# A change to a kernel

A Trainium2 kernel in Tile for eight cores. Each change is traced through the code before it is run; then its result is given, and at the end why.

## The inputs

From the reference program:

~~~python
D_MODEL = 1024
BATCH = 1
SEQ = 256
DEPTH = 2
N_EVEN = (DEPTH + 1) // 2
N_ODD = DEPTH // 2
EPS = 1e-6
ROPE_THETA = 500000.0
Q_BLOCK = 128
MOBA_HEADS = 8
MOBA_HEAD_DIM = 64
MOBA_ROT = MOBA_HEAD_DIM // 4
MOBA_BLOCK = 256
MOBA_TOPK = 3
RET_HEADS = 8
RET_DK = 64
RET_DV = 128
RET_CHUNK = 128
RET_THETA = 10000.0
MOBA_W = MOBA_HEADS * MOBA_HEAD_DIM
RET_QK_W = RET_HEADS * RET_DK
RET_V_W = RET_HEADS * RET_DV
EVEN_IN = 3 * MOBA_W + 2 * RET_QK_W + 2 * RET_V_W
EVEN_OUT = MOBA_W + RET_V_W
MLA_HEADS = 16
MLA_NOPE = 64
MLA_ROPE = 32
MLA_V = 64
MLA_Q_RANK = 512
MLA_KV_RANK = 256
MLA_DOWN = MLA_Q_RANK + MLA_KV_RANK + MLA_ROPE
PEER_HEADS = 8
PEER_NKEYS = 128
PEER_EXPERTS = PEER_NKEYS * PEER_NKEYS
PEER_DKEY = 128
PEER_TOPK = 16
PEER_CHUNK = 128
kernel_name = "hybrid_moba_retnet_mla_peer"
_drawn_inputs = setup_float32
def setup_float32(seed: int = 0) -> dict:
    key = jax.random.key(0)
    ks = jax.random.split(key, 17)
    f32 = jnp.float32
    def nrm(k, shape, scale):
        return jax.random.normal(k, shape, f32) * scale
    def gain(k, shape):
        return 1.0 + 0.02 * jax.random.normal(k, shape, f32)
    return {
        "x": nrm(ks[0], (BATCH, SEQ, D_MODEL), 1.0),
        "attn_norm": gain(ks[1], (DEPTH, D_MODEL)),
        "ffn_norm": gain(ks[2], (DEPTH, D_MODEL)),
        "ev_w_in": nrm(ks[3], (N_EVEN, D_MODEL, EVEN_IN), D_MODEL ** -0.5),
        "ev_ret_gn": gain(ks[4], (N_EVEN, RET_V_W)),
        "ev_w_o": nrm(ks[5], (N_EVEN, EVEN_OUT, D_MODEL), EVEN_OUT ** -0.5),
        "od_w_down": nrm(ks[6], (N_ODD, D_MODEL, MLA_DOWN), D_MODEL ** -0.5),
        "od_q_norm": gain(ks[7], (N_ODD, MLA_Q_RANK)),
        "od_w_uq": nrm(ks[8], (N_ODD, MLA_Q_RANK, MLA_HEADS * (MLA_NOPE + MLA_ROPE)), MLA_Q_RANK ** -0.5),
        "od_kv_norm": gain(ks[9], (N_ODD, MLA_KV_RANK)),
        "od_w_ukv": nrm(ks[10], (N_ODD, MLA_KV_RANK, MLA_HEADS * (MLA_NOPE + MLA_V)), MLA_KV_RANK ** -0.5),
        "od_w_o": nrm(ks[11], (N_ODD, MLA_HEADS * MLA_V, D_MODEL), (MLA_HEADS * MLA_V) ** -0.5),
        "peer_wq": nrm(ks[12], (DEPTH, D_MODEL, PEER_HEADS * PEER_DKEY), D_MODEL ** -0.5),
        "peer_keys": nrm(ks[13], (DEPTH, PEER_HEADS, 2, PEER_NKEYS, PEER_DKEY // 2), (PEER_DKEY // 2) ** -0.5),
        "peer_u": nrm(ks[14], (DEPTH, PEER_EXPERTS, D_MODEL), D_MODEL ** -0.5),
        "peer_v": nrm(ks[15], (DEPTH, PEER_EXPERTS, D_MODEL), PEER_HEADS ** -0.5),
        "final_norm": gain(ks[16], (D_MODEL,)),
    }
def setup_float32(seed=0):
    import zlib
    import numpy as np
    out = dict(_drawn_inputs(seed))
    spreads = {}
    factors = {'od_q_norm': 6.715, 'od_kv_norm': 4.529, 'final_norm': 2.86}
    for name, (base, spread) in spreads.items():
        noise = np.random.default_rng([zlib.crc32(name.encode()), seed]).standard_normal(out[name].shape)
        drawn = base * np.exp(spread * noise) if base else spread * noise
        out[name] = __import__('jax').numpy.asarray(drawn.astype(out[name].dtype))
    for name, factor in factors.items():
        out[name] = (out[name] * factor).astype(out[name].dtype)
    return out
def setup_inputs():
    return {k: jnp.asarray(v).astype(jnp.bfloat16) for k, v in setup_float32(0).items()}
~~~

## The kernel

This version passes the check below. Parts that the changes do not touch are left out, as marked.

~~~python
import numpy as np
import ml_dtypes
import concourse.bass as bass
from concourse import mybir
from concourse.kernels.custom_comms.mesh import tile_mesh_einops_device
BF = mybir.dt.bfloat16
F32 = mybir.dt.float32
F16 = mybir.dt.float16
I32 = mybir.dt.int32
U16 = mybir.dt.uint16
OP = mybir.AluOpType
ACT = mybir.ActivationFunctionType
AX = mybir.AxisListType
G8 = [list(range(8))]
EPS = 1e-6
# ... lines 16 to 24 stand in the diff
        "od_w_uq": (None, None, e),
        "od_w_ukv": (None, None, e),
        "peer_u": (None, e, None),
        "peer_v": (None, e, None),
    }
def _bf(a):
    return np.ascontiguousarray(np.asarray(a, np.float32).astype(ml_dtypes.bfloat16))
def _rope(S, rot, theta):
    inv = 1.0 / (theta ** (np.arange(0, rot, 2, dtype=np.float64) / rot))
    ang = np.arange(S, dtype=np.float64)[None, :] * inv[:, None]
    return np.cos(ang), np.sin(ang)
def _consts():
    ident = np.eye(128)
    tri = np.where(np.arange(128)[None, :] <= np.arange(128)[:, None], 0.0, -1e30)
    iota = np.tile(np.arange(128.0)[None, :], (128, 1))
    r = np.arange(128)
    hm = (r[:, None] // 16 % 2 == np.arange(2)[None, :]) * 1.0
    sel = (r[:, None] % 16 == np.arange(16)[None, :]) * 1.0
# ... lines 43 to 58 left out
    cb = np.concatenate([ident, tri, iota, pm, hm, sel], 1)
    i7 = np.tile(np.arange(128, dtype=np.int32)[None, :], (128, 2)).view(np.float32)
    pos = np.tile(((NC - np.arange(NC)) * PB)[None, :], (128, 1))
    f = lambda a: np.asarray(a, np.float32)
    cf1 = np.concatenate([f(ident), f(pe), f(ce), f(se)], 1)
    cf2 = np.concatenate([i7, f(pos)], 1)
    cf3 = f(cm)
    dec = np.zeros((8, 128, 256))
    for h in range(8):
        lg = np.log(1.0 - 2.0 ** (-5.0 - h))
        d = np.arange(256)[None, :] - np.arange(128)[:, None]
        dec[h] = np.where(d >= 0, np.exp(lg * np.maximum(d, 0)), 0.0) * (64.0 ** -0.5)
    return _bf(cb), cf1, cf2, cf3, f(dec.reshape(1024, 256))
def kernel(tc, ins, outs):
    nc = tc.nc
    V, A, P, T, S = nc.vector, nc.scalar, nc.gpsimd, nc.tensor, nc.sync
    cbn, cf1n, cf2n, cf3n, decn = _consts()
    cbd, cf1d, cf2d, cf3d, decd = [nc.inline_tensor(np.ascontiguousarray(a), nm) for a, nm in
                                   ((cbn, "cb"), (cf1n, "cf1"), (cf2n, "cf2"), (cf3n, "cf3"), (decn, "dec"))]
    pid = S.partition_id()
    with tc.sbuf_pool(name="w", bufs=1) as wp, tc.sbuf_pool(name="act", bufs=1) as ap, \
            tc.sbuf_pool(name="rot", bufs=2) as rot, \
            tc.psum_pool(name="ps", bufs=6) as psp, tc.psum_pool(name="bg", bufs=2) as bgp, \
            tc.manual_schedule(engines={nc.tensor.engine, nc.vector.engine, nc.scalar.engine, nc.sync.engine}):
        def ps(shape, dt=F32, name="ps"):
            return psp.tile(shape, dt, name=name, tag="ps")
# ... lines 85 to 89 left out
        def a2a(dst, src):
            tile_mesh_einops_device(tc, dst, src, rearrange="R p S f -> S p R f", replica_groups=G8)
        x_sb = ap.tile([128, 2, 1024], BF, name="x_sb", tag="gs")
        for a in range(2):
            S.dma_start(out=x_sb[:, a], in_=ins["x"][0][a * 128:(a + 1) * 128, :])
        cb = wp.tile([128, cbn.shape[1]], BF, name="cbt")
        A.dma_start(out=cb[:], in_=cbd[:])
        ident, tri, iota, sumM = cb[:, 0:128], cb[:, 128:256], cb[:, 256:384], cb[:, 384:512]
        hpar, sel = cb[:, 512:514], cb[:, 514:530]
        gra = wp.tile([16, 128], BF, name="gra")
        A.dma_start(out=gra[:], in_=ins["attn_norm"].rearrange("a (b p) -> (a b) p", p=128))
        gr = wp.tile([31, 128], BF, name="gr")
        P.dma_start(out=gr[0:16, :], in_=ins["ffn_norm"].rearrange("a (b p) -> (a b) p", p=128))
        P.dma_start(out=gr[16:20, :], in_=ins["od_q_norm"].rearrange("a (b p) -> (a b) p", p=128))
        P.dma_start(out=gr[20:22, :], in_=ins["od_kv_norm"].rearrange("a (b p) -> (a b) p", p=128))
        P.dma_start(out=gr[22:30, :], in_=ins["final_norm"].rearrange("(b p) -> b p", p=128))
# ... lines 106 to 110 left out
        cf1 = wp.tile([128, cf1n.shape[1]], F32, name="cf1t", tag="cf1")
# ... lines 112 to 124 left out
        cf2 = wp.tile([128, cf2n.shape[1]], F32, name="cf2t")
        S.dma_start(out=cf2[:], in_=cf2d[:])
        wq0 = wp.tile([128, 8, 1024], BF, name="wq0", tag="W2")
# ... lines 128 to 133 left out
        S.dma_start(out=wq0[:, 0:6], in_=wqs[0][:, 0:6])
        i7, posc = cf2[:, 0:256].bitcast(I32), cf2[:, 256:256 + NC]
        wuq = wp.tile([128, 4, 2, 128], BF, name="wuq")
        wukv = wp.tile([128, 2, 256], BF, name="wukv")
        bufA = wp.tile([128, 8, 2048], BF, name="bufA")
        bufB = wp.tile([128, 16, 1024], BF, name="bufB")
        mhalf = wp.tile([128, 2], F32, name="mhalf")
        P.memset(mhalf[:], -0.5)
        epst = wp.tile([128, 1], F32, name="epst")
        P.memset(epst[:], EPS)
        onesD = wp.tile([128, 3, 128], BF, name="onesD")
        P.memset(onesD[:, 0, :], 1.0 / 1024)
        P.memset(onesD[:, 1, :], 1.0 / 512)
        P.memset(onesD[:, 2, :], 1.0 / 256)
        onesF = wp.tile([128, 128], F32, name="onesF")
        P.memset(onesF[:], 1.0)
        identH = wp.tile([128, 128], F16, name="identH")
        P.tensor_copy(identH[:], ident)
        iox = wp.tile([128, 128, 16], BF, name="iox")
        P.tensor_copy(iox[:], iota.unsqueeze(2).to_broadcast((128, 128, 16)))
        qbd = wp.tile([128, 2, 8, 2, 2, 16], BF, name="qbd")
        P.memset(qbd[:], 0.0)
        def warm(n):
            if n == 0:
                return
            t = ps([128, 256])
# ... lines 160 to 169 left out
        def keysT(kn, l):
            pk = ps([128, 8, 128], BF)
            for hh in range(8):
                T.transpose(pk[:, hh, :], kn[:, hh].rearrange("n h d -> n (h d)"), ident)
            kT = wp.tile([128, 8, 128], BF, name=f"kT{l}", tag="kT")
            V.tensor_copy(kT[:], pk[:])
            return kT
        def load_e(l, which, q, dst, dep=None):
            dma_after(dep, out=dst, in_=ins[which][l][q * 512:(q + 1) * 512, :].rearrange("(a p) d -> p a d", p=128))
        bq = lambda q: bufB[:, q * 4:(q + 1) * 4, :]
        def tr_unit(src, a, e, eng):
            tr_split(src, a, e, eng)()
        def tr_split(src, a, e, eng):
            pt = bgp.tile([128, 8, 128], BF, name="bgt", tag="bgt")
            for b in range(8):
                T.transpose(pt[:, b, :], src[:, a, b * 128:(b + 1) * 128], ident)
            dd = bufA[:, :, e * 128:(e + 1) * 128]
            return lambda: (A.copy if eng == "A" else V.tensor_copy)(dd, pt[:])
        ss = ap.tile([128, 2], F32, name="ss")
        junk = ap.tile([128, 2, 1024], BF, name="junk", tag="ag")
        for a in range(2):
            A.activation(junk[:, a], x_sb[:, a, :], ACT.Square, accum_out=ss[:, a:a + 1])
        pts = []
        warm(5)
        for a in range(2):
            pt = ps([128, 8, 128], BF)
# ... lines 196 to 198 left out
            if a == 0:
                pg = ps([128, 64], BF)
# ... lines 201 to 209 left out
        def rstd_x():
            V.tensor_scalar(ms[:], ss[:], 1.0 / 1024, EPS, OP.mult, OP.add)
            P.tensor_tensor(rs[:], ms[:], mhalf[:], OP.pow)
        xh = ap.tile([128, 2, 2, 8, 128], BF, name="xh", tag="ga")
        xf = ap.tile([128, 2, 8, 128], F32, name="xf", tag="gd")
        zsl = [slice(4 * z, 4 * z + 4) for z in range(2)]
        for z in range(2):
            for a in range(2):
                V.tensor_tensor(xf[:, a, zsl[z]], pts[a][:, zsl[z]], gc[:, 4 * z:4 * z + 4].unsqueeze(2).to_broadcast((128, 4, 128)), OP.mult)
                A.copy(xh[:, 0, a, zsl[z]], xf[:, a, zsl[z]])
            for a in range(2):
                (V if z == a else P).tensor_tensor(xh[:, 1, a, zsl[z]], xf[:, a, zsl[z]], xh[:, 0, a, zsl[z]], OP.subtract)
# ... lines 222 to 227 left out
        pqk = [ps([128, 256]) for _ in range(2)]
        qkf = ap.tile([128, 2, 256], F32, name="qkf", tag="qkf")
        def qkproj(j, b0, b1):
# ... lines 231 to 233 left out
            if b1 == 8:
                A.copy(qkf[:, j, :], pqk[j][:])
        qkproj(0, 0, 4)
        qkproj(1, 0, 4)
        prb = ps([128, 256])
# ... lines 239 to 242 left out
        V.tensor_tensor(cer[:], ce, prb[:], OP.mult)
        V.tensor_tensor(ser[:], se, prb[:], OP.mult)
# ... lines 245 to 248 left out
        def vproj(a, b0, b1):
            if b0 == 0:
                pv[a] = ps([128, 320])
# ... lines 252 to 254 left out
        def vev_a(a):
            A.activation(vbt[:, a, :], pv[a][:, 0:192], ACT.Copy, scale=rs[:, a:a + 1])
            A.activation(th[:, a, :], pv[a][:, 192:320], ACT.Tanh, scale=rsh[:, a:a + 1])
        def vev_v(a):
            gx = rot.tile([128, 128], F32, name="gx", tag="gx")
            V.tensor_scalar_mul(gx[:], pv[a][:, 192:320], rs[:, a:a + 1])
            V.scalar_tensor_tensor(sg[:, a, :], th[:, a, :], 1.0, gx[:], OP.add, OP.mult)
        t1 = ap.tile([128, 2, 256], F32, name="t1", tag="rot1")
        t2 = ap.tile([128, 2, 256], F32, name="t2", tag="rot2")
        qk = ap.tile([128, 2, 256], F32, name="qk", tag="ror")
        def rope_j(j):
            pp = ps([128, 256])
            T.matmul(pp[:], peF, qkf[:, j], start=True, stop=True)
            V.tensor_tensor(t1[:, j], qkf[:, j], cer[:], OP.mult)
            V.tensor_tensor(t2[:, j], pp[:], ser[:], OP.mult)
            V.tensor_tensor(qk[:, j], t1[:, j], t2[:, j], OP.add)
# ... lines 271 to 275 left out
        def att_scores(qT, kT):
            sc = ps([128, 384])
            T.matmul(sc[:, 0:128], qT[:, 0:128], kT[:, 0:128], start=True, stop=False)
            T.matmul(sc[:, 0:128], ident, tri, start=False, stop=True)
            T.matmul(sc[:, 128:256], qT[:, 128:256], kT[:, 0:128], start=True, stop=True)
            T.matmul(sc[:, 256:384], qT[:, 128:256], kT[:, 128:256], start=True, stop=False)
            T.matmul(sc[:, 256:384], ident, tri, start=False, stop=True)
            return sc
        ust = {}
        def att_max(sc, scale, nm):
            mx = rot.tile([128, 2], F32, name=nm + "mx", tag="atmx")
            V.reduce_max(mx[:, 0:1], sc[:, 0:128], axis=AX.X)
            V.reduce_max(mx[:, 1:2], sc[:, 128:384], axis=AX.X)
            nm_ = rot.tile([128, 2], F32, name=nm + "nmx", tag="atnmx")
            ust['nms'] = V.tensor_scalar_mul(nm_[:], mx[:], -scale)
            return nm_
        def att_exp(sc, nm_, scale, nm, dt):
            pb = ap.tile([128, 384], dt, name=nm + "pb", tag="atpb" if dt == F32 else "atpb" + nm)
            sm = rot.tile([128, 2], F32, name=nm + "sm", tag="atsm")
            A.activation(pb[:, 0:128], sc[:, 0:128], ACT.Exp, bias=nm_[:, 0:1], scale=scale, accum_out=sm[:, 0:1])
            A.activation(pb[:, 128:384], sc[:, 128:384], ACT.Exp, bias=nm_[:, 1:2], scale=scale, accum_out=sm[:, 1:2])
            return pb, sm
        def att_norm(pb, sm, nm, dt):
            ri = rot.tile([128, 2], F32, name=nm + "ri", tag="atri")
            V.reciprocal(ri[:], sm[:])
            V.tensor_scalar_mul(pb[:, 0:128], pb[:, 0:128], ri[:, 0:1])
            V.tensor_scalar_mul(pb[:, 128:384], pb[:, 128:384], ri[:, 1:2])
        def att_tr(pn, nm, dt, idn, eng):
            pt = ps([128, 384], dt)
            for z in range(3):
                T.transpose(pt[:, z * 128:(z + 1) * 128], pn[:, z * 128:(z + 1) * 128], idn)
            pT = ap.tile([128, 384], dt, name=nm + "pT", tag="atpT" if dt == F32 else "atpT" + nm)
            if eng == "A":
                A.copy(pT[:], pt[:])
# ... lines 310 to 312 left out
        sc = att_scores(qk[0:64, 0, :], qk[0:64, 1, :])
        prs = ps([128, 384])
# ... lines 315 to 317 left out
        nmx = att_max(sc, 0.125, "at")
        pb, sm = att_exp(sc, nmx, 0.125, "at", F32)
        vev_a(0)
        srT = ap.tile([128, 384], F32, name="srT", tag="srT")
        V.tensor_tensor(srT[:, 0:256], prs[:, 0:256], dec[:], OP.mult)
        V.tensor_tensor(srT[:, 256:384], prs[:, 256:384], dec[:, 0:128], OP.mult)
        att_norm(pb, sm, "at", F32)
        vev_v(0)
        vproj(1, 0, 6)
        pT = att_tr(pb, "at", F32, identF, "V")
        vproj(1, 6, 8)
        vev_a(1)
        A.preload_act_table(ACT.Sqrt)
        pr = ps([128, 2, 128])
# ... lines 332 to 342 left out
        A.activation(rr[:], mv[:, :, 1], ACT.Sqrt, bias=epst[:])
        T.transpose(pg[:, 16:47], gr[:], ident[0:31, 0:31])
        pao = ps([64, 256])
# ... lines 346 to 348 left out
        snd0 = ap.tile([128, 8, 128], BF, name="snd0", tag="gs")
        P.memset(snd0[64:128, :, 64:128], 0.0)
        v8 = lambda t: t.rearrange("p (s t) -> p s t", t=32)
        A.copy(snd0[0:64, :, 64:96], v8(pao[:]))
        bo = ap.tile([128, 2, 128], F32, name="bo", tag="hn")
        dr = ap.tile([128, 2, 128], F32, name="dr", tag="dg")
        for a in range(2):
            V.scalar_tensor_tensor(bo[:, a, :], pr[:, a, :], mv[:, a, 0:1], sg[:, a, :], OP.subtract, OP.mult)
        V.reciprocal(rr[:], rr[:])
# ... lines 358 to 362 left out
        V.tensor_tensor(snd0[0:64, :, 96:128], v8(pao[:]), snd0[0:64, :, 64:96], OP.subtract)
        v4_ = lambda t: t.rearrange("p (s t) -> p s t", t=32)
        for a in range(2):
            pbo = ps([128, 128])
            T.matmul(pbo[:], bo[:, a, :], dr[:, a, :], start=True, stop=True)
            sl = slice(4 * a, 4 * a + 4)
            A.activation(snd0[:, sl, 0:32], v4_(pbo[:]), ACT.Copy, scale=hgn[:])
            V.scalar_tensor_tensor(snd0[:, sl, 32:64], v4_(pbo[:]), hgn[:], snd0[:, sl, 0:32], OP.mult, OP.subtract)
        rcv0 = ap.tile([128, 8, 128], BF, name="rcv0", tag="gd")
        a2a(rcv0[:], snd0[:])
        warm(10)
        kT0 = keysT(kn0, 0)
        pxo = ps([128, 8, 32], BF)
# ... lines 376 to 379 left out
        def resid_w0(rcv):
            i_rcv = V.tensor_copy(rcv[64:128, 0:8:2, 64:128], rcv[0:64, 1:8:2, 64:128])
            dma_after(i_rcv, out=wq0[:, 6:8], in_=wqs[0][:, 6:8])
            load_e(0, "peer_u", 0, bq(0), i_rcv)
            pp = ps([128, 8, 64])
# ... lines 385 to 389 left out
            V.tensor_tensor(h[:], h[:], pp[:, :, 0:32], OP.add)
            V.tensor_tensor(h[:], h[:], pp[:, :, 32:64], OP.add)
        def resid_w1(rcv, wo1):
            pp = ps([128, 8, 32])
# ... lines 394 to 396 left out
            return V.tensor_tensor(h[:], h[:], pp[:], OP.add)
        hv = h[:].rearrange("p b (f t) -> p f b t", f=2)
        def resid_half(rcv, hf):
            pp = ps([128, 128])
            for r in range(8):
                T.matmul(pp[:], ident, rcv[:, r, :], start=(r == 0), stop=(r == 7))
            return V.tensor_tensor(hv[:, hf], hv[:, hf], pp[:].rearrange("p (b t) -> p b t", t=16), OP.add)
        def norm_stat(src, nb, gcol, oi, tg, nw=0, fill=None):
            sq = ap.tile([128, nb, 32], BF, name="sq" + tg, tag="sq" + tg)
            A.activation(sq[:], src[:], ACT.Square)
            hg = ap.tile([128, nb, 32], F32, name="hg" + tg, tag="hg" + tg)
            P.tensor_tensor(hg[:], src[:], gc[:, gcol:gcol + nb].unsqueeze(2).to_broadcast((128, nb, 32)), OP.mult)
            pm = ps([128, 32])
            for b in range(nb):
                T.matmul(pm[:], onesD[:, oi, :], sq[:, b, :], start=(b == 0), stop=(b == nb - 1))
            warm(nw)
            r = ap.tile([128, 32], F32, name="rstd" + tg, tag="rstd" + tg)
            A.activation(r[:], pm[:], ACT.Sqrt, bias=epst[:])
            V.reciprocal(r[:], r[:])
            if fill:
                fill()
            return hg, r[:].unsqueeze(1).to_broadcast((128, nb, 32))
        def norm_own(src, nb, gcol, oi, dst, tg="m"):
            hg, r = norm_stat(src, nb, gcol, oi, tg)
            V.tensor_tensor(dst, hg[:], r, OP.mult)
        def allgather(src, nf, nm, dt=BF):
            g = ap.tile([128, 8, nf], dt, name=nm, tag="ag")
            tile_mesh_einops_device(tc, g[:], src, repeat="R p f -> S p R f", replica_groups=G8)
            return g
        def peer(l, gcol, wq, keyT, on_ag, bg, order, on_gd, tail, bgl, vhook, fill=None):
            acts = {}
            def do(n):
                (acts.get(n) or bg[n])() if (n in acts or n in bg) else None
            hg, r = norm_stat(h, 8, gcol, 0, "m", 10, fill)
            hb = ap.tile([128, 8, 32], BF, name="hb", tag="hb")
            V.tensor_tensor(hb[:], hg[:], r, OP.mult)
            g = allgather(hb[:].rearrange("p b t -> p (b t)"), 256, f"pg{l}")
            g4 = g[:].rearrange("p r (b t) -> p r b t", t=32)
            hf = ap.tile([128, 8, 32], F32, name="hf", tag="hn")
            i_hf = V.tensor_tensor(hf[:], hg[:], r, OP.mult)
            hl = ap.tile([128, 8, 2, 32], BF, name="hl", tag="hl")
            A.copy(hl[:, :, 0, :], hb[:])
            V.tensor_tensor(hl[:, :, 1, :], hf[:], hb[:], OP.subtract)
            A.preload_act_table(ACT.Gelu)
            bgl()
            on_ag(i_hf)
            kT = keyT()
            pq = ps([128, 8, 2, 32])
            for hh in range(8):
                for b in range(8):
                    T.matmul(pq[:, hh], wq[:, b, hh * 128:(hh + 1) * 128], hl[:, b].rearrange("p x t -> p (x t)"), start=(b == 0), stop=(b == 7))
            qx = ap.tile([128, 2, 8, 32], BF, name="qx", tag="qh")
            qd = ap.tile([128, 8, 32], F32, name="qd", tag="qd")
# ... lines 450 to 472 stand in the diff
                    for j in range(4):
# ... lines 474 to 621 stand in the diff
                    im = V.tensor_tensor(gav[:, hf_, e:e + 4], gav[:, hf_, e:e + 4], gd[:, hf_].rearrange("p r i t -> p i r t")[:, e:e + 4], OP.mult)
                    if e == 0:
                        on_gd(hf_, im)
            for z in range(4):
# ... lines 626 to 632 stand in the diff
            for hf_ in range(2):
                if hf_ == 1 and l == 1:
                    mul(1)
                for gi, (m0, nm) in enumerate([(0, 4), (4, 4)] if hf_ == 0 else [(0, 4), (4, 2), (6, 1), (7, 1)]):
                    po = ps([128, nm, 128])
                    for e0, e1 in [(0, 16)]:
                        for m in range(m0, m0 + nm):
                            for e in range(e0, e1):
# ... lines 641 to 646 stand in the diff
                        mul(1)
                    dst = snds[hf_][:, :, m0:m0 + nm, :].rearrange("p s b t -> p b s t")
                    src = po[:].rearrange("p b (s t) -> p b s t", t=16)
                    if gi % 2 == 0 or hf_ == 0:
                        i = A.copy(dst, src)
                    else:
                        i = V.tensor_copy(dst, src)
                a2a(rcvt[:, hf_], snds[hf_][:].rearrange("p s b t -> p s (b t)"))
                rcvs.append(rcvt[:, hf_])
            return rcvs
        resid_w0(rcv0)
        ust["t"] = wp.tile([128, 12, 1024], BF, name="ust1", tag="W1")
        us = lambda z: ust["t"][:, z * 4:z * 4 + 4, :]
        usrc = [bq(0), bq(1), us(0), us(1)]
        u1src = [us(2), us(0), us(1), bq(0)]
        def on_ag0(i):
# ... lines 663 to 666 left out
        def trp(k, engs="A"):
            q = k // 2
            for a in range(2):
                aa = (k % 2) * 2 + a
                tr_unit(usrc[q], aa, q * 4 + aa, engs[a % len(engs)])
            if k in (1, 3):
                load_e(0, "peer_v", q, bq(q))
        bg0 = {"pre": lambda: trp(1, "AV"), "post": lambda: None}
        for k in range(2, 8):
            bg0[f"t{k}"] = lambda k=k: trp(k)
        def on_gd0(hf_, i):
            if hf_ == 0:
# ... lines 679 to 681 left out
                for hh in range(2):
                    dma_after(i, out=wuq[:, :, hh, 0:96], in_=ins["od_w_uq"][0].rearrange("(b p) c -> p b c", p=128)[:, :, hh * 96:(hh + 1) * 96])
                dma_after(i, out=wukv[:], in_=ins["od_w_ukv"][0].rearrange("(b p) c -> p b c", p=128))
                dma_after(i, out=tab[:, 0:256], in_=cf3d[:])
                dma_after(i, out=tab[:, 256:288], in_=cf3d[:, bass.ds(pid * 32, 32)])
                ust["kn1"] = load_keys(1, i)
                P.tensor_scalar(wdn[:, :, 800:816], wdn[:, :, 784:800], -1.0, None, OP.mult)
                P.tensor_copy(wdn[:, :, 816:832], wdn[:, :, 768:784])
                P.tensor_scalar(wuq[:, :, :, 96:112], wuq[:, :, :, 80:96], -1.0, None, OP.mult)
                P.tensor_copy(wuq[:, :, :, 112:128], wuq[:, :, :, 64:80])
                ust["wuk"] = wuk = wp.tile([128, 2, 2, 128], BF, name="wuk", tag="dec")
                P.memset(wuk[:], 0.0)
                P.tensor_copy(wuk[:, :, :, 0:64], wukv[:].rearrange("p b (h c) -> p b h c", h=2)[:, :, :, 0:64])
            else:
                for q in range(2):
                    load_e(1, "peer_u", q, u1src[q], i)
        def load_h(q, z, dep):
            dma_after(dep, out=u1src[q][:, 2 * z:2 * z + 2], in_=ins["peer_u"][1][q * 512 + z * 256:q * 512 + z * 256 + 256, :].rearrange("(a p) d -> p a d", p=128))
        def load_late(i):
# ... lines 701 to 707 stand in the diff
        def bgd(n, engs, sep=False):
            fs = []
            for i in range(n):
                q, a = bgs.pop(0)
                fs.append(tr_split(u1src[q], a, q * 4 + a, engs[i]))
            return fs if sep else lambda: [f() for f in fs]
        def bgt(n, engs="A"):
            for i in range(n):
                q, a = bgs.pop(0)
                tr_unit(u1src[q], a, q * 4 + a, engs[i % len(engs)])
        load_late(resid_half(rcvs[0], 0))
        wq1 = ust["wq1"]
        bgt(3, "VA")
        resid_half(rcvs[1], 1)
        wo1 = bufB[:, 8:16, :]
        hn = ap.tile([128, 8, 32], F16, name="hnm", tag="hn")
        hg, r = norm_stat(h, 8, 8, 0, "m", fill=lambda: bgt(2))
        V.tensor_tensor(hn[:], hg[:], r, OP.mult)
        pdc = ps([128, 7, 32])
# ... lines 727 to 734 left out
        P.memset(csn[0:64, 6, :], 0.0)
# ... lines 736 to 738 left out
        P.tensor_tensor(hg2[:], cf[:], gc[:, 32:38].unsqueeze(2).to_broadcast((128, 6, 32)), OP.mult)
        V.tensor_tensor(csn[64:128, 6, :], pdc[64:128, 6, :], tab[64:128, 256:288], OP.mult)
        bgt(1, "V")
        pm2 = ps([128, 2, 32])
# ... lines 743 to 745 left out
        A.activation(r2[:], pm2[:], ACT.Sqrt, bias=epst[:])
        V.reciprocal(r2[:], r2[:])
        bgt(2)
        V.tensor_tensor(csn[:, 0:4, :], hg2[:, 0:4], r2[:, 0].unsqueeze(1).to_broadcast((128, 4, 32)), OP.mult)
        i = V.tensor_tensor(csn[:, 4:6, :], hg2[:, 4:6], r2[:, 1].unsqueeze(1).to_broadcast((128, 2, 32)), OP.mult)
        A.preload_act_table(ACT.Exp)
# ... lines 752 to 754 left out
        bgt(2, "VA")
        bgt(1, "V")
        c4 = cg[:].rearrange("p r (b t) -> p r b t", t=32)
        qm = ap.tile([128, 2, 256], F16, name="qm", tag="ror")
        km = ap.tile([128, 2, 256], F16, name="km", tag="km")
        for hh in range(2):
            pkm = ps([128, 256])
            for b in range(2):
                T.matmul(pkm[:], wuk[:, b, hh], c4[:, :, 4 + b, :], start=(b == 0), stop=False)
            T.matmul(pkm[:], sumM, c4[:, :, 6, :], start=False, stop=True)
            A.copy(km[:, hh], pkm[:])
            pqm = ps([128, 256])
            for b in range(4):
                T.matmul(pqm[:], wuq[:, b, hh, :], c4[:, :, b, :], start=(b == 0), stop=(b == 3))
            V.tensor_tensor(qm[:, hh], pqm[:], tab[:, 0:256], OP.mult)
        ckc = ap.tile([128, 2, 256], F16, name="ckc", tag="sg")
        P.tensor_copy(ckc[:].rearrange("p b (r t) -> p r b t", t=32), c4[:, :, 4:6, :])
# ... lines 772 to 774 left out
        scs = [att_scores(qm[:, hh, :], km[:, hh, :]) for hh in range(2)]
        pvm = ps([128, 2, 2, 64])
# ... lines 777 to 779 left out
        fin = bgd(2, "VA")
        nms = [att_max(scs[hh], sct, f"m{hh}") for hh in range(2)]
        pbs = [att_exp(scs[hh], nms[hh], sct, f"m{hh}", F16) for hh in range(2)]
        A.copy(vm[:], pvm[:])
        load_h(3, 1, ust['nms'])
        for hh in range(2):
            att_norm(pbs[hh][0], pbs[hh][1], f"m{hh}", F16)
        pTs = [att_tr(pbs[hh][0], f"m{hh}", F16, identH[:], "VA"[hh]) for hh in range(2)]
        A.preload_act_table(ACT.Sqrt)
        for hh in range(2):
            pT = pTs[hh]
            po = ps([128, 256])
# ... lines 792 to 795 left out
            i = V.tensor_copy(oT[64 * hh:64 * hh + 64, :], po[64 * hh:64 * hh + 64, :])
        rcvo = ap.tile([128, 8, 32], F16, name="rcvo")
        a2a(rcvo[:], oT[:].rearrange("p (s t) -> p s t", t=32))
        dma_after(i, out=wq1[:, 4:8], in_=wqs[1][:, 4:8])
# ... lines 800 to 802 left out
        fin2 = bgd(2, "AV", True)
        def on_ag1(i):
# ... lines 805 to 807 left out
        def final_a(rcv, hf_):
# ... lines 809 to 812 left out
            V.tensor_tensor(hg[:], hv[:, hf_], gc[:, 38:46].unsqueeze(2).to_broadcast((128, 8, 16)), OP.mult)
            fhb[hf_] = (sq, hg)
        def final_b(hf_):
            sq, hg = fhb[hf_]
            pm = ps([16, 1])
            for b in range(8):
                T.matmul(pm[:], sq[:, b, :], onesD[:, 0, 0:1], start=(b == 0), stop=(b == 7))
            pf = [ps([16, n, 128], BF) for n in (5, 3)]
            for b in range(8):
                T.transpose(pf[b // 5][:, b % 5, :], hg[:, b, :], ident)
            r = ap.tile([16, 1], F32, name=f"rstdf{hf_}", tag="rstdm")
            A.activation(r[:], pm[:], ACT.Sqrt, bias=epst[0:16])
            V.reciprocal(r[:], r[:])
            fo = ap.tile([16, 8, 128], BF, name=f"fo{hf_}", tag="xo")
            V.tensor_scalar_mul(fo[:, 0:5], pf[0][:], r[:])
            A.activation(fo[:, 5:8], pf[1][:], ACT.Copy, scale=r[:])
            fhb[hf_] = fo
        def final_c(hf_):
            fg = wp.tile([16, 8, 1024], BF, name=f"fg{hf_}", tag=("W2", "W1")[hf_])
            tile_mesh_einops_device(tc, fg[:], fhb[hf_][:].rearrange("p b d -> p (b d)"), repeat="R p f -> S p R f", replica_groups=G8)
            S.dma_start(out=outs[0][0].rearrange("(r f p) d -> f p r d", p=16, f=2)[hf_], in_=fg[:])
        def tail1(gi, rcvt):
            if gi == 2:
                final_a(rcvt[:, 0], 0)
# ... lines 837 to 843 stand in the diff
        final_c(1)
~~~

## The check

Each version is built for the chip and then run in the instruction-level simulator with its race detector on. The run must end, and the outputs must be finite and agree with the reference within bounds. A version can fail by a data race, a semaphore race, a deadlock, NaN or inf, wrong values, a read of memory that it has not written, or a refusal by the build. The simulator fills memory that was never written with NaN and refuses most reads of bytes that still belong to an earlier tile. Tile gives a tile its slot at its first write; tiles of one tag take their slots in the order in which the code first writes them, while other ready work may be reordered; a deadlock over slots is found when the kernel is built. The race detector takes semaphore waits and drains, with what follows from them, as order. Queue order serves between TensorE's matmuls and transposes, except in the row-tile case below; on another engine it does not order a compute instruction's write after an earlier compute instruction's read, whatever the distance. It also counts as data races, when nothing orders them, two engines on one PSUM bank and 32-partition quadrant, reads included; two matmuls from different row tiles of one tiling mode into one bank and quadrant; and two Pool instructions in which different Q7 cores both read or both write the same 16 partitions, the cores being counted from each operand's start partition. A wait on an engine's compute instruction covers its earlier compute instructions. Most reads of SBUF or PSUM bytes last written under another tensor's name are refused, padding included.

## Change 1, to the kernel above

~~~diff
--- before.py
+++ after.py
@@ -16,9 +16,8 @@
 SEGS = [(0, 1, 16), (1, 4, 8), (4, 8, 3), (8, 16, 1)]
 NC = 60
 PB = 16384.0
-NA = 6
-ORD0 = "s0 ra0 c0 exp0 q1 t2 c1 t3 s1 rb0 c2 t4 p30 b00 b01 b02 c3 t5 c4 ra1 oh0 exp1 t6 c5 t7 rb1 m0 m1 c6 p31 m2 c7 b10 b11 m3 b12".split()
-ORD1 = "u0 s0 ra0 exp0 q1 v0 rb0 c1 s1 c2 p30 b00 b01 b02 c3 c4 oh0 ra1 exp1 c5 rb1 c6 c7 m0 m1 m2 m3 p31 b10 b11 b12".split()
+ORD0 = "s0 s1 ra0 ra1 c0 t2 c1 rc exp t3 rb c2 t4 c3 p3 b00 b01 b02 t5 c4 o00 o01 b10 b11 b12 t6 c5 o10 o11 t7 c6 m0 m1 m2 c7 m3".split()
+ORD1 = "a0 s0 ra0 u0 s1 ra1 u1 rc exp v0 v1 c2 rb c3 c4 p3 b00 b01 b02 c5 o00 a6 o01 b10 b11 u6 v6 m0 m1 m2 c7 m3 b12".split()
 def input_shard_spec():
     e = ("core_a", "core_b", "hbm")
     return {
@@ -450,23 +449,20 @@
             psc = [None, None]
             def qcopy(f):
                 fs = slice(16 * f, 16 * f + 16)
-                if f == 0:
-                    A.copy(qx[:, 0, :, fs], pq[:, :, 0, fs])
+                A.copy(qx[:, 0, :, fs], pq[:, :, 0, fs])
                 V.tensor_tensor(qd[:, :, fs], pq[:, :, 0, fs], qx[:, 0, :, fs], OP.subtract)
                 V.tensor_tensor(qx[:, 1, :, fs], pq[:, :, 1, fs], qd[:, :, fs], OP.add)
                 for x in range(2):
                     for hh in range(2):
                         for p in range(2):
                             dd = qbd[64 * hh:64 * hh + 64, x, 4 * p:4 * p + 4, f, hh, :]
-                            src = qx[64 * p:64 * p + 64, x, hh::2, 16 * f:16 * f + 16]
-                            if f == 1:
-                                P.tensor_copy(dd, src)
-                            elif x == 0 and hh == 1:
-                                P.tensor_copy(dd, src)
+                            src = qx[64 * p:64 * p + 64, x, hh::2, fs]
+                            if f == 0 and x == 1:
+                                V.tensor_copy(dd, src)
                             elif hh == 0:
                                 A.copy(dd, src)
                             else:
-                                V.tensor_copy(dd, src)
+                                P.tensor_copy(dd, src)
             def scores(f):
                 psc[f] = ps([128, 2, 128])
                 for p in range(2):
@@ -474,148 +470,181 @@
                         for x in range(2):
                             T.matmul(psc[f][32 * j:32 * j + 32, p, :], qbd[:, x, 4 * p + j, f].rearrange("q h t -> q (h t)"), kT[:, 4 * p + j, :], start=(x == 0), stop=(x == 1), tile_position=(0, 32 * j))
             qcopy(0)
-            A.copy(qx[:, 0, :, 16:32], pq[:, :, 0, 16:32])
+            qcopy(1)
             do("pre")
-            acts["q1"] = lambda: qcopy(1)
             ga = ap.tile([128, 16, 256], BF, name="ga", tag="ga")
-            def u_chunk(e2):
-                pu = ps([128, 2, 256])
+            def u_mm(pu, e2, j):
+                e = e2 * 2 + j
+                for b in range(8):
+                    T.matmul(pu[:, j, :], bufA[:, b, e * 128:(e + 1) * 128], g4[:, :, b, :], start=(b == 0), stop=(b == 7))
+            def u_gelu(pu, e2):
+                A.activation(ga[:, e2 * 2:e2 * 2 + 2, :], pu[:], ACT.Gelu)
+            pus = {}
+            def uh(k):
+                pus[k] = ps([128, 2, 256])
+                u_mm(pus[k], k, 0)
+            def um(k):
+                if k not in pus:
+                    uh(k)
+                u_mm(pus[k], k, 1)
+            def uc(k):
+                um(k)
+                u_gelu(pus[k], k)
+            for k in range(8):
+                acts[f"a{k}"] = lambda k=k: uh(k)
+                acts[f"u{k}"] = lambda k=k: um(k)
+                acts[f"v{k}"] = lambda k=k: u_gelu(pus[k], k)
+                acts[f"c{k}"] = lambda k=k: uc(k)
+            def at(shape, dt, nm, tag=None):
+                return ap.tile(shape, dt, name=nm, tag=tag or nm)
+            st = {}
+            v16 = at([128, 2, 2, 16], F32, "v16")
+            top = at([128, 2, 16], F32, "top")
+            cand = at([128, 2, NC], F32, "cand")
+            pos2 = posc.unsqueeze(1).to_broadcast((128, 2, NC))
+            two = lambda t: t.to_broadcast((128, 2, NC))
+            def route_a(f):
+                sc = at([128, 2, 128], F32, f"sc{f}", ("rot1", "rot2")[f])
+                V.scalar_tensor_tensor(sc[:].rearrange("p a n -> p (a n)").bitcast(I32), psc[f][:].rearrange("p b n -> p (b n)").bitcast(I32), -128, i7, OP.bitwise_and, OP.bitwise_or)
                 for j in range(2):
-                    e = e2 * 2 + j
-                    for b in range(8):
-                        T.matmul(pu[:, j, :], bufA[:, b, e * 128:(e + 1) * 128], g4[:, :, b, :], start=(b == 0), stop=(b == 7))
-                return lambda: A.activation(ga[:, e2 * 2:e2 * 2 + 2, :], pu[:], ACT.Gelu)
-            for e2 in range(8):
-                acts[f"c{e2}"] = lambda e2=e2: u_chunk(e2)()
-            acts["u0"] = lambda: acts.update(v0=u_chunk(0))
-            st = [{}, {}]
-            def at(f, shape, dt, nm, tag=None):
-                t = ap.tile(shape, dt, name=f"{nm}{f}", tag=tag or f"{nm}{f}")
-                st[f][nm] = t
-                return t
-            def route_a(f):
-                sc = at(f, [128, 2, 128], F32, "sc", ("rot1", "rot2")[f])
-                V.scalar_tensor_tensor(sc[:].rearrange("p a n -> p (a n)").bitcast(I32), psc[f][:].rearrange("p b n -> p (b n)").bitcast(I32), -128, i7, OP.bitwise_and, OP.bitwise_or)
-                v16 = at(f, [128, 2, 16], F32, "v16")
+                    V.max(v16[:, f, j, 0:8], sc[:, j, :])
                 for j in range(2):
-                    V.max(v16[:, j, 0:8], sc[:, j, :])
+                    V.match_replace(sc[:, j, :], v16[:, f, j, 0:8], sc[:, j, :], -1e30)
                 for j in range(2):
-                    V.match_replace(sc[:, j, :], v16[:, j, 0:8], sc[:, j, :], -1e30)
-                for j in range(2):
-                    V.max(v16[:, j, 8:16], sc[:, j, :])
-                cand = at(f, [128, NC], F32, "cand")
-                code = at(f, [128, NC], F32, "code")
-                i1f = at(f, [128, 16], F32, "i1f")
-                i2f = at(f, [128, 16], F32, "i2f")
-                ix = at(f, [128, 2, 16], I32, "ix")
-                def outer(dst, s1, s2, eng):
-                    o = 0
-                    for a0, a1, nb in SEGS:
-                        na = a1 - a0
-                        n = na * nb
-                        eng.tensor_tensor(dst[:, o:o + n].rearrange("p (x y) -> p x y", y=nb),
-                                          s1[:, a0:a1].unsqueeze(2).to_broadcast((128, na, nb)),
-                                          s2[:, 0:nb].unsqueeze(1).to_broadcast((128, na, nb)), OP.add)
-                        o += n
-                outer(cand, v16[:, 0], v16[:, 1], V)
+                    V.max(v16[:, f, j, 8:16], sc[:, j, :])
+            def outer(dst, s1, s2, eng):
+                o = 0
+                for a0, a1, nb in SEGS:
+                    na = a1 - a0
+                    n = na * nb
+                    sh = (128, 2, na, nb)
+                    eng.tensor_tensor(dst[:, :, o:o + n].rearrange("p f (x y) -> p f x y", y=nb),
+                                      s1[:, :, a0:a1].unsqueeze(3).to_broadcast(sh), s2[:, :, 0:nb].unsqueeze(2).to_broadcast(sh), OP.add)
+                    o += n
+            def route_c():
+                outer(cand, v16[:, :, 0], v16[:, :, 1], V)
+                ix = at([128, 2, 2, 16], I32, "ix")
                 V.tensor_scalar(ix[:], v16[:].bitcast(I32), 127, None, OP.bitwise_and)
-                top = at(f, [128, 16], F32, "top")
-                V.max(top[:, 0:8], cand[:])
-                V.tensor_scalar_mul(i1f[:], ix[:, 0, :], 128.0)
-                V.tensor_copy(i2f[:], ix[:, 1, :])
-                dm = at(f, [128, NC], F32, "dm")
-                V.tensor_scalar(dm[:], cand[:], top[:, 0:1], None, OP.subtract)
+                for f in range(2):
+                    V.max(top[:, f, 0:8], cand[:, f])
+                i1f = at([128, 2, 16], F32, "i1f")
+                i2f = at([128, 2, 16], F32, "i2f")
+                V.tensor_scalar_mul(i1f[:], ix[:, :, 0, :], 128.0)
+                V.tensor_copy(i2f[:], ix[:, :, 1, :])
+                st["dm"] = dm = at([128, 2, NC], F32, "dm")
+                V.tensor_tensor(dm[:], cand[:], two(top[:, :, 0:1]), OP.subtract)
+                st["code"] = code = at([128, 2, NC], F32, "code")
                 outer(code, i1f, i2f, P)
-                P.tensor_tensor(code[:], code[:], posc, OP.add)
-            def do_exp(f):
-                th2 = at(f, [128, NC], F32, "th2")
-                A.activation(th2[:], st[f]["dm"][:], ACT.Tanh, scale=0.5)
-            def route_b(f):
-                cand, code, top, th2 = [st[f][n] for n in ("cand", "code", "top", "th2")]
-                c2_ = at(f, [128, NC], F32, "c2_")
-                V.match_replace(c2_[:], top[:, 0:8], cand[:], -1e30)
-                V.max(top[:, 8:16], c2_[:])
-                ex = at(f, [128, NC], BF, "ex")
+                P.tensor_tensor(code[:], code[:], pos2, OP.add)
+            def do_exp():
+                st["th2"] = th2 = at([128, 2, NC], F32, "th2")
+                A.activation(th2[:], st["dm"][:], ACT.Tanh, scale=0.5)
+            def route_b():
+                code, th2 = st["code"], st["th2"]
+                c2_ = at([128, 2, NC], F32, "c2_")
+                for f in range(2):
+                    V.match_replace(c2_[:, f], top[:, f, 0:8], cand[:, f], -1e30)
+                for f in range(2):
+                    V.max(top[:, f, 8:16], c2_[:, f])
+                ex = at([128, 2, NC], BF, "ex")
                 V.tensor_scalar(ex[:], th2[:], 1.0, None, OP.add)
-                gk = at(f, [128, NC], F32, "gk")
-                kk = at(f, [128, 2, NC], F32, "kk")
-                kt = at(f, [128, 2, 16], F32, "kt")
-                V.scalar_tensor_tensor(kk[:, 0], cand[:], top[:, 15:16], code[:], OP.is_ge, OP.mult)
-                V.tensor_tensor(gk[:], ex[:].bitcast(U16), posc, OP.add)
-                V.max(kt[:, 0, 0:8], kk[:, 0])
-                V.scalar_tensor_tensor(kk[:, 1], cand[:], top[:, 15:16], gk[:], OP.is_ge, OP.mult)
-                V.match_replace(kk[:, 0], kt[:, 0, 0:8], kk[:, 0], -1.0)
-                V.max(kt[:, 1, 0:8], kk[:, 1])
-                V.max(kt[:, 0, 8:16], kk[:, 0])
-                V.match_replace(kk[:, 1], kt[:, 1, 0:8], kk[:, 1], -1.0)
-                V.max(kt[:, 1, 8:16], kk[:, 1])
-                pk3 = at(f, [128, 3, 16], BF, "pk3")
-                ki = at(f, [128, 2, 16], I32, "ki")
-                ij = at(f, [128, 2, 16], I32, "ij")
-                gt = at(f, [128, 16], I32, "gt")
-                gv = at(f, [128, 16], F32, "gv")
-                zs = at(f, [128, 1], F32, "zs")
+                gk = at([128, 2, NC], F32, "gk", "dm")
+                kk = at([128, 2, 2, NC], F32, "kk")
+                kt = at([128, 2, 2, 16], F32, "kt")
+                V.tensor_tensor(c2_[:], cand[:], two(top[:, :, 15:16]), OP.is_ge)
+                V.tensor_tensor(gk[:], ex[:].bitcast(U16), pos2, OP.add)
+                V.tensor_tensor(kk[:, 0], c2_[:], code[:], OP.mult)
+                V.tensor_tensor(kk[:, 1], c2_[:], gk[:], OP.mult)
+                rows = [(c, f) for c in range(2) for f in range(2)]
+                for c, f in rows:
+                    V.max(kt[:, c, f, 0:8], kk[:, c, f])
+                for c, f in rows:
+                    V.match_replace(kk[:, c, f], kt[:, c, f, 0:8], kk[:, c, f], -1.0)
+                for c, f in rows:
+                    V.max(kt[:, c, f, 8:16], kk[:, c, f])
+                pk4 = at([128, 4, 2, 16], BF, "pk4")
+                ki = at([128, 2, 2, 16], I32, "ki")
+                ij = at([128, 3, 2, 16], I32, "ij")
+                gt = at([128, 2, 16], I32, "gt")
+                gv = at([128, 2, 16], F32, "gv")
+                zs = at([128, 2], F32, "zs")
+                vmk = at([128, 8, 2, 16], BF, "vmk")
+                p3 = ps([128, 8, 16])
+                st["r3"] = r3 = at([128, 4, 2, 16], BF, "r3")
+                def spread(c0, c1):
+                    n = 2 * (c1 - c0)
+                    cs = slice(2 * c0, 2 * c1)
+                    V.tensor_tensor(vmk[:, cs], pk4[:, c0:c1].rearrange("p c f k -> p (c f) k").unsqueeze(2).to_broadcast((128, n, 2, 16)),
+                                    hpar.unsqueeze(1).unsqueeze(3).to_broadcast((128, n, 2, 16)), OP.mult)
+                def turn(c0, c1):
+                    for c in range(2 * c0, 2 * c1):
+                        for j in range(4):
+                            sl = slice(32 * j, 32 * j + 32)
+                            T.matmul(p3[sl, c, :], vmk[sl, c].rearrange("p h k -> p (h k)"), sel[sl], start=True, stop=True, tile_position=(32 * j, 32 * j))
+                def back(c0, c1):
+                    V.tensor_copy(r3[:, c0:c1].rearrange("p c f t -> p (c f) t"), p3[:, 2 * c0:2 * c1])
                 V.tensor_copy(ki[:], kt[:])
-                V.tensor_scalar(ki[:], ki[:], 16383, None, OP.bitwise_and)
-                V.tensor_scalar(gt[:], ki[:, 1], 16, None, OP.logical_shift_left)
-                V.tensor_scalar(ij[:, 0], ki[:, 0], 7, None, OP.logical_shift_right)
+                V.tensor_scalar(ij[:, 0], ki[:, 0], 11, 7, OP.logical_shift_right, OP.bitwise_and)
+                V.tensor_scalar(ij[:, 1], ki[:, 0], 7, 15, OP.logical_shift_right, OP.bitwise_and)
+                V.tensor_scalar(ij[:, 2], ki[:, 0], 127, None, OP.bitwise_and)
+                V.tensor_scalar(gt[:], ki[:, 1], 16383, 16, OP.bitwise_and, OP.logical_shift_left)
+                V.tensor_copy(pk4[:, 0:3], ij[:])
                 gu = gt[:].bitcast(F32)
                 V.tensor_scalar(gv[:], gu, -1.0, 2.0, OP.mult, OP.add)
-                V.tensor_scalar(ij[:, 1], ki[:, 0], 127, None, OP.bitwise_and)
+                spread(0, 3)
                 V.reciprocal(gv[:], gv[:])
-                V.tensor_copy(pk3[:, 0:2], ij[:])
-                V.scalar_tensor_tensor(gv[:], gu, 1.0, gv[:], OP.mult, OP.mult, accum_out=zs[:])
-                V.reciprocal(zs[:], zs[:])
-                V.tensor_scalar_mul(pk3[:, 2], gv[:], zs[:])
-                vmk = at(f, [128, 3, 2, 16], BF, "vmk")
-                V.tensor_tensor(vmk[:], pk3[:].unsqueeze(2).to_broadcast((128, 3, 2, 16)),
-                                hpar.unsqueeze(1).unsqueeze(3).to_broadcast((128, 3, 2, 16)), OP.mult)
-            def do_p3(f):
-                p3 = ps([128, 3, 16])
-                vmk = st[f]["vmk"]
-                for c in range(3):
-                    for j in range(4):
-                        sl = slice(32 * j, 32 * j + 32)
-                        T.matmul(p3[sl, c, :], vmk[sl, c].rearrange("p h k -> p (h k)"), sel[sl], start=True, stop=True, tile_position=(32 * j, 32 * j))
-                r3 = at(f, [128, 3, 16], BF, "r3")
-                V.tensor_copy(r3[:], p3[:])
-                g32 = at(f, [128, NA], F32, "g32")
-                A.copy(g32[:], p3[:, 2, 0:NA])
+                V.tensor_tensor(gv[:], gu, gv[:], OP.mult)
+                V.reduce_sum(zs[:], gv[:], axis=AX.X)
+                st["turn"], st["back"] = turn, back
+                def gate_end():
+                    V.reciprocal(zs[:], zs[:])
+                    V.tensor_tensor(pk4[:, 3], gv[:], zs[:].unsqueeze(2).to_broadcast((128, 2, 16)), OP.mult)
+                    spread(3, 4)
+                st["ge"] = gate_end
+            def do_p3():
+                st["ge"]()
+                st["turn"](0, 4)
+                st["back"](0, 4)
             for f in range(2):
                 acts[f"s{f}"] = lambda f=f: scores(f)
                 acts[f"ra{f}"] = lambda f=f: route_a(f)
-                acts[f"exp{f}"] = lambda f=f: do_exp(f)
-                acts[f"rb{f}"] = lambda f=f: route_b(f)
-                acts[f"p3{f}"] = lambda f=f: do_p3(f)
+            acts["rc"] = route_c
+            acts["exp"] = do_exp
+            acts["rb"] = route_b
+            acts["p3"] = do_p3
             oh = wp.tile([128, 2, 2, 128, 16], BF, name=f"oh{l}", tag="W2")
             gs = ap.tile([128, 2, 128, 16], BF, name="gs", tag="gs")
             gd = ap.tile([128, 2, 8, 16, 16], BF, name="gd", tag="gd")
-            def bc(c, hf_):
-                return st[hf_]["r3"][:, c, :].unsqueeze(1).to_broadcast((128, 128, 16))
-            def do_b(hf_, z):
-                if z < 2:
-                    V.tensor_tensor(oh[:, hf_, z], iox[:], bc(z, hf_), OP.is_equal)
-                    for t in range(NA if z == 0 else 0):
-                        o_ = oh[:, hf_, 0, :, t]
-                        A.activation(o_, o_, ACT.Copy, scale=st[hf_]["g32"][:, t:t + 1])
+            def do_b(f, z):
+                r3 = st["r3"]
+                def eq(dst, n, c, t0=0, t1=16):
+                    V.tensor_tensor(dst, iox[:, 0:n, t0:t1], r3[:, c, f, t0:t1].unsqueeze(1).to_broadcast((128, n, t1 - t0)), OP.is_equal)
+                if z == 0:
+                    st[f] = hi, lo = at([128, 8, 16], BF, f"hi{f}", ("kk", "th2")[f]), at([128, 16, 16], BF, f"lo{f}", ("rot1", "rot2")[f])
+                    eq(hi[:], 8, 0)
+                    (V if f else P).tensor_tensor(hi[:], hi[:], r3[:, 3, f, :].unsqueeze(1).to_broadcast((128, 8, 16)), OP.mult)
+                    eq(lo[:], 16, 1)
                 else:
-                    o_ = oh[:, hf_, 0, :, NA:16]
-                    V.tensor_tensor(o_, o_, st[hf_]["r3"][:, 2, NA:16].unsqueeze(1).to_broadcast((128, 128, 16 - NA)), OP.mult)
-            def do_oh(hf_):
-                for t4 in range(4):
+                    hi, lo = st[f]
+                    t0, t1 = 8 * z - 8, 8 * z
+                    eq(oh[:, f, 1, :, t0:t1], 128, 2, t0, t1)
+                    V.tensor_tensor(oh[:, f, 0, :, t0:t1].rearrange("p (a b) t -> p a b t", b=16),
+                                    hi[:, :, t0:t1].unsqueeze(2).to_broadcast((128, 8, 16, 8)),
+                                    lo[:, :, t0:t1].unsqueeze(1).to_broadcast((128, 8, 16, 8)), OP.mult)
+            def do_oh(f, z, engs):
+                for t4 in (2 * z, 2 * z + 1):
                     pgt = ps([128, 4, 128])
                     for t in range(4):
-                        T.matmul(pgt[:, t, :], oh[:, hf_, 1, :, t4 * 4 + t], oh[:, hf_, 0, :, t4 * 4 + t], start=True, stop=True)
-                    dst = gs[:, hf_, :, t4 * 4:t4 * 4 + 4].rearrange("p i t -> p t i")
-                    if hf_ == 1 and t4 % 2 == 1:
-                        V.tensor_copy(dst, pgt[:])
-                    else:
-                        A.copy(dst, pgt[:])
-                a2a(gd[:, hf_].rearrange("p r i t -> p r (i t)"), gs[:, hf_].rearrange("p (s i) t -> p s (i t)", s=8))
-            for hf_ in range(2):
+                        T.matmul(pgt[:, t, :], oh[:, f, 1, :, t4 * 4 + t], oh[:, f, 0, :, t4 * 4 + t], start=True, stop=True)
+                    dst = gs[:, f, :, t4 * 4:t4 * 4 + 4].rearrange("p i t -> p t i")
+                    (A.copy if engs[t4 % 2] == "A" else V.tensor_copy)(dst, pgt[:])
+                if z == 1:
+                    a2a(gd[:, f].rearrange("p r i t -> p r (i t)"), gs[:, f].rearrange("p (s i) t -> p s (i t)", s=8))
+            for f in range(2):
                 for z in range(3):
-                    acts[f"b{hf_}{z}"] = lambda hf_=hf_, z=z: do_b(hf_, z)
-                acts[f"oh{hf_}"] = lambda hf_=hf_: do_oh(hf_)
+                    acts[f"b{f}{z}"] = lambda f=f, z=z: do_b(f, z)
+                acts[f"o{f}0"] = lambda f=f: do_oh(f, 0, "AA")
+                acts[f"o{f}1"] = lambda f=f: do_oh(f, 1, "AA" if f else "AV")
             gav = ga[:].rearrange("p e (r f t) -> p f e r t", r=8, f=2)
             def mul(hf_, zs=range(4)):
                 for e in [4 * z for z in zs]:
@@ -626,7 +655,6 @@
                 acts[f"m{z}"] = lambda z=z: mul(0, [z])
             for n in order:
                 do(n)
-            A.preload_act_table(ACT.Sqrt)
             rcvs = []
             snds = [ap.tile([128, 8, 8, 16], BF, name=f"snd{f}", tag=("qkf", "ror")[f]) for f in range(2)]
             rcvt = ap.tile([128, 2, 8, 128], BF, name="rcv", tag="ag")
@@ -641,6 +669,8 @@
                                 T.matmul(po[:, m - m0, :], bufB[:, e, m * 128:(m + 1) * 128], gav[:, hf_, e], start=(e == 0), stop=(e == 15))
                             for n in vhook.get(m + 8 * hf_, ()):
                                 do(n)
+                            if m + 8 * hf_ == 3:
+                                A.preload_act_table(ACT.Sqrt)
                             if hf_ == 1:
                                 tail(m, rcvt)
                     if hf_ == 0 and gi == 0 and l == 0:
@@ -701,7 +731,7 @@
             load_e(1, "peer_u", 2, u1src[2], i)
             load_h(3, 0, i)
             ust["wq1"] = load_wq(1, i)
-        rcvs = peer(0, 16, wq0, lambda: kT0, on_ag0, bg0, ORD0, on_gd0, lambda *a: None, bgl=lambda: trp(0, "VA"), vhook={2: ["oh1"]})
+        rcvs = peer(0, 16, wq0, lambda: kT0, on_ag0, bg0, ORD0, on_gd0, lambda *a: None, bgl=lambda: trp(0, "VA"), vhook={})
         wdn, tab, wuk = ust["wdn"], ust["tab"], ust["wuk"]
         kn1 = ust["kn1"]
         bgs = [(q, a) for q in range(4) for a in range(4)]
@@ -837,7 +867,7 @@
             if gi == 4:
                 final_b(0)
                 final_c(0)
-        rcvs = peer(1, 24, wq1, lambda: keysT(kn1, 1), on_ag1, {}, ORD1, lambda *a: None, tail1, fill=fin2[0], bgl=fin2[1], vhook={3: ["oh1"]})
+        rcvs = peer(1, 24, wq1, lambda: keysT(kn1, 1), on_ag1, {}, ORD1, lambda *a: None, tail1, fill=fin2[0], bgl=fin2[1], vhook={2: ["o10", "o11"]})
         warm(8)
         final_a(rcvs[1], 1)
         final_b(1)
~~~

### Trace

1. Hunks in diff order.
- Hunk 1: drops `NA` and rewrites `ORD0` and `ORD1`.
- Hunk 2 (`qcopy`): the engine split of the copies into `qbd`; pq, qx and qd stay.
- Hunk 3: `qcopy(1)` moves forward. `u_chunk` is split into `uh`/`um`/`u_gelu`. Routing now covers both halves in one set of tiles: v16, top, cand, code, dm, th2, c2_, kk, kt, pk4, vmk, r3. New tag sharing is gk on "dm", hi0 on "kk", hi1 on "th2", lo0/lo1 on "rot1"/"rot2". The one-hot is factored 8x16, and `do_oh` is split in two.
- Hunks 4 and 5: the Sqrt preload moves to m = 3.
- Hunks 6 and 7: the vhooks become `{}` and `{2: ["o10", "o11"]}`.

2. Orders: does every name resolve, and does each chunk run once? ORD0 has c0 to c7, t2 to t7, m0 to m3, six b's and four o's. ORD1 has a0/u0/v0, u1/v1, c2 to c5, a6/u6/v6 and c7. `u1` calls `um(1)`, which finds no key and calls `uh(1)`. Its o10 and o11 come from the vhook. `trp(k)` fills e = 2k and 2k+1, which chunk k reads. t2 precedes c2, t5 precedes c5 and t7 precedes c7; trp(0) comes from `bgl` and trp(1) from "pre". `m2` covers e 8 to 11, from c4 and c5. `m3` needs c6 and c7 and follows c7 in both orders. Closed.

3. `qcopy`: qx[:, 0, :, fs] is now written by `A.copy` for either f, before `V.tensor_tensor(qd...)`. Each qbd block is written once. For f=0, x=1 all four go to VectorE; elsewhere hh=0 goes to ScalarE and hh=1 to Pool. The zeros off the diagonal come from `P.memset(qbd[:], 0.0)`. Pool reads only qx in SBUF, so the GpSimd ban on PSUM is respected.

4. Could those Pool copies, starting at partition 64, clash with a neighbouring full-width Pool instruction? The Trainium skill's GPSIMD page warns that consecutive Pool instructions are no barrier between cores. Before them stands the printed `hg` multiply in norm_stat. VectorE reads hg to make hf, hl comes from hf and hb, pq from hl, and qx from pq, so the copies follow its completion. After them stands `outer(code, i1f, i2f, P)`. It waits on VectorE's i1f, which follows both route_a calls, which read psc, whose matmuls read all of qbd. Between the copies, every operand starts at 0 or 64 and spans 64 partitions, so counting from the start gives the same core for the same partitions. Closed among printed instructions.

5. PSUM: are six slots enough? A slot is taken at first write, so `p3 = ps(...)` in route_b holds nothing until `turn`. At ORD1's densest point pq, pu0, psc0, psc1, pu1 and pu2 make six. pq is released by the qcopies, and psc0/psc1 by route_a, all coded earlier. ScalarE's `exp` stands before `v0` and needs only dm, which VectorE makes from s0 and s1. No later TensorE work is needed, so pu0 and pu1 drain. At the vhook one po and two pgt are live. No cycle.

6. Accumulation: pu is [128, 2, 256] fp32, 2048 bytes, one bank. The group of j=0 ends before j=1's `start`, which clears bits but not data. Work between a0 and u0 goes to other tiles. p3 writes eight columns blocks with tile_position (32j, 32j): different row tiles go to different quadrants, and one quadrant always has the same row tile. Each is a single matmul with `start=True`, so the clearing of bits loses nothing. Closed.

7. route_c: `outer` writes offsets 0, 16, 16+24=40, 40+12=52, ending at 52+8=60 = NC. The operands have three free dimensions (2, na, nb), the same rank as the existing `gd` multiply. Every cand element is written for both f before max reads it. i1f and i2f come from ix, which masks v16 after all 16 values are there.

8. route_b numbers: dm is at most 0, so ex is at most 1 and its bf16 bits at most 16256, below 16384. pos reaches 60*16384 = 983040, so pos+code stays below 2^24 and is exact in fp32. `c2_` is reused as the mask after its second max has read it. Multiplying the mask by code and by gk equals the former fused is_ge and mult. Keys in c=0 and c=1 sort by pos alike, so pairs stay matched.

9. Decoding: code = pos + 128*i1 + i2. Bits 11 to 13 are i1>>4, bits 7 to 10 are i1&15, and the low seven are i2. The shifts and masks match: `11, 7`, `7, 15`, `127`. Both ops in each tensor_scalar are bitwise. gt masks 14 bits and shifts by 16, giving the fp32 bits of ex. gv = u/(2-u) equals exp(dm) since u = 1+tanh(dm/2). `reduce_sum` over the innermost axis gives [128, 2] in F32. The earlier in-place mask of ki is no longer needed.

10. spread and turn: for (0, 3) n = 6 and cs is 0:6; for (3, 4) n = 2 and cs is 6:8. So all eight vmk rows exist before `turn(0, 4)`, because do_p3 calls `st["ge"]()` first. `back` writes all of r3.

11. do_b: for z=0, hi compares with 0..7 in r3 row 0 and is multiplied by gate row 3; lo compares with row 1. For z=1 t is 0:8, for z=2 t is 8:16. `oh[:, f, 0]` viewed as a=8, b=16 has index 16a+b = i1. `oh[:, f, 1]` tests row 2, i2. The matmul operands in do_oh keep the old roles. t4 = 0, 1 then 2, 3 read columns 0..15, and all three b's precede the o's; ORD1's b12 is last before the vhook.

12. Shared tags: is a live tile overwritten? gk's first write needs dm's last reader, the Tanh of `exp`, and exp precedes rb in both orders. hi0 follows kk's last max, hi1 follows ex's read of th2, and lo0/lo1 follow the sc maxes. Each slot is bufs=1, and Tile makes the new first write wait for the release. All those releases stand earlier in code order. hi0's Pool multiply is between VectorE's write and VectorE's read of one tile, so Tile adds the waits. The preceding Pool work, `code`, was already consumed by VectorE.

13. Remaining: the vhook at m=2 sends hf 1 of layer 1 before `mul(1)` at hf_=1. Layer 0 sends it in ORD0, before its `mul(1)`. The Sqrt preload follows every Gelu. Space: gk's 480 bytes vanish into dm, more than the added 128 each for ij and vmk and 64 each for pk4 and r3, less the dropped g32.

14. Weighing: no fault was found. The riskiest new access is hi1/hi0 taking "th2" and "kk". It is closed by `V.tensor_scalar(ex[:], th2[:], ...)` and the final `V.max(kt[:, c, f, 8:16], ...)`, both coded before any do_b. What remains is the omitted parts and unprinted Pool work inside the collectives. The forecast is a pass.

Verdict before the run: it passes the check (chance of passing: 85 in 100).

### Result

The version passed the check.

## Why change 1 passed

A near version read memory that it had not written, or went out of bounds:

~~~text
concourse.bass_interp.WorkerFailure: Worker process crashed during simulation: 1 (exit code 1), 2 (exit code 1), 3 (exit code 1), 4 (exit code 1), 5 (exit code 1), 6 (exit code 1), 7 (exit code 1), 8 (exit code 1)
Worker 1 raised RuntimeError: Attempt to read data for sbuf tensor ga_2157 (id: 154) accessed memory that's potentially conflicting with
- ga_733 (line 475, id: 76)
(The other workers' errors are in this exception's `raised`, and on stderr.)
~~~

From that version to this one:

~~~diff
--- before.py
+++ after.py
@@ -18,5 +18,5 @@
 PB = 16384.0
 ORD0 = "s0 s1 ra0 ra1 c0 t2 c1 rc exp t3 rb c2 t4 c3 p3 b00 b01 b02 t5 c4 o00 o01 b10 b11 b12 t6 c5 o10 o11 t7 c6 m0 m1 m2 c7 m3".split()
-ORD1 = "a0 s0 ra0 u0 s1 ra1 u1 rc exp v0 v1 c2 rb c3 c4 a5 p3 b00 b01 b02 c5 o00 a6 o01 b10 b11 u6 v6 m0 m1 b12 m2 m3 c7".split()
+ORD1 = "a0 s0 ra0 u0 s1 ra1 u1 rc exp v0 v1 c2 rb c3 c4 p3 b00 b01 b02 c5 o00 a6 o01 b10 b11 u6 v6 m0 m1 m2 c7 m3 b12".split()
 def input_shard_spec():
     e = ("core_a", "core_b", "hbm")
@@ -603,7 +603,7 @@
                 st["ge"] = gate_end
             def do_p3():
-                st["turn"](0, 3)
-                st["back"](0, 3)
                 st["ge"]()
+                st["turn"](0, 4)
+                st["back"](0, 4)
             for f in range(2):
                 acts[f"s{f}"] = lambda f=f: scores(f)
@@ -623,11 +623,6 @@
                     st[f] = hi, lo = at([128, 8, 16], BF, f"hi{f}", ("kk", "th2")[f]), at([128, 16, 16], BF, f"lo{f}", ("rot1", "rot2")[f])
                     eq(hi[:], 8, 0)
-                    if f == 0:
-                        eq(lo[:], 16, 1)
-                        st["turn"](3, 4)
-                        st["back"](3, 4)
-                    P.tensor_tensor(hi[:], hi[:], r3[:, 3, f, :].unsqueeze(1).to_broadcast((128, 8, 16)), OP.mult)
-                    if f == 1:
-                        eq(lo[:], 16, 1)
+                    (V if f else P).tensor_tensor(hi[:], hi[:], r3[:, 3, f, :].unsqueeze(1).to_broadcast((128, 8, 16)), OP.mult)
+                    eq(lo[:], 16, 1)
                 else:
                     hi, lo = st[f]
@@ -675,5 +670,5 @@
                             for n in vhook.get(m + 8 * hf_, ()):
                                 do(n)
-                            if m + hf_ == 1:
+                            if m + 8 * hf_ == 3:
                                 A.preload_act_table(ACT.Sqrt)
                             if hf_ == 1:
@@ -873,5 +868,5 @@
                 final_b(0)
                 final_c(0)
-        rcvs = peer(1, 24, wq1, lambda: keysT(kn1, 1), on_ag1, {}, ORD1, lambda *a: None, tail1, fill=fin2[0], bgl=fin2[1], vhook={0: ["o10"], 1: ["o11"]})
+        rcvs = peer(1, 24, wq1, lambda: keysT(kn1, 1), on_ag1, {}, ORD1, lambda *a: None, tail1, fill=fin2[0], bgl=fin2[1], vhook={2: ["o10", "o11"]})
         warm(8)
         final_a(rcvs[1], 1)
~~~

The weak place is the gate multiply on `ga` in layer 1. `mul(0, [z])` reads and rewrites `gav[:, hf_, e:e + 4]` with e = 4z, so `m3` touches e 12 to 15. `u_gelu` of chunk k writes e 2k and 2k+1, so of the chunks only `c7` fills e 14 and 15. The passing `ORD1` has `m2 c7 m3`, and `ORD0` also has `c7 m3`; every read of `ga` then follows its writer.

The near `ORD1` has `m2 m3 c7`. There `m3` reads e 14 and 15 of the new `ga` before anything has written them under that name. The tag "ga" has one slot, so those bytes still hold the earlier `ga`. The message names both: `ga_2157` read, `ga_733` conflicting. `peer` makes one `ga` per call and is called for layer 0 first, so these are the layer 1 and layer 0 tiles. It does not name the instruction. `m0`, `m1` and `m2` read e 0 to 11, already written by chunks 0 to 5, and `v6` wrote e 12 and 13, which leaves `m3`. The other hunks between the two versions neither read nor write `ga`.

The deciding rule, that most reads of bytes last written under another tensor's name are refused, comes from the stated check and the message. Tile orders a read after writes already traced, not after one coded later. The near version would also be numerically wrong, since `c7` would overwrite the product in e 14 and 15; the run stopped before outputs were compared.

On a chip. No chip run of this version is shown, and a pass in the simulator leaves that open.

The trace in hindsight. Step 2 decided it: "`m3` needs c6 and c7 and follows c7 in both orders" is exactly what the near version breaks. Step 14 ranked the "th2" and "kk" reuse as riskiest instead; that reuse is sound.

Step 5 is false at "At the vhook one po and two pgt are live": `vhook={2: ["o10", "o11"]}` runs t4 = 0 to 3, four `pgt` tiles, five with `po`, still within six slots. Other counts hold: 60 candidates, 983040, 480 bytes against 384 added.

Step 4 speaks only for printed Pool work, and step 14 leaves omitted lines and the collectives open. The pass settles those doubts for the simulator only.

To carry over. When a schedule string is reordered, check for each consumer entry (here `m3`, e 12 to 15) that every entry writing its slice (`c6` or `v6`, and `c7`) stands before it in that same string.
